# A change to a kernel

A Trainium2 kernel in Tile. Each change is traced through the code before it is run; then its result is given, and at the end why.

## The inputs

From the reference program:

~~~python
D_MODEL = 1024
BATCH = 1
SEQ = 1024
DEPTH = 1
CHUNK = 64
N_MEM = 256
MEM_HEADS = 4
MEM_HEAD_DIM = D_MODEL // MEM_HEADS
MIX_WIDTH = D_MODEL
HG_WIDTH = MIX_WIDTH // 2
HG_HEADS = 4
HG_HEAD_DIM = HG_WIDTH // HG_HEADS
SB_WIDTH = MIX_WIDTH - HG_WIDTH
SB_HEADS = 8
SB_HEAD_DIM = SB_WIDTH // SB_HEADS
SB_BLOCK = 128
D_FF = 2816
IN_COLS = 4 * HG_WIDTH + 3 * SB_WIDTH
EPS = 1e-6
kernel_name = "hybrid_hgrn2_stickbreaking_macaron_layer"
_drawn_inputs = setup_inputs
def setup_inputs(seed: int = 0) -> dict:
    key = jax.random.key(seed)
    ks = jax.random.split(key, 24)
    f32 = jnp.float32
    def w(k, shape, fan_in, gain=1.0):
        return (jax.random.normal(k, shape, f32) * (gain * fan_in ** -0.5)).astype(f32)
    def norm_gain(k, shape):
        return (1.0 + 0.02 * jax.random.normal(k, shape, f32)).astype(f32)
    return {
        "x": jax.random.normal(ks[0], (BATCH, SEQ, D_MODEL), f32),
        "mem": jax.random.normal(ks[1], (BATCH, N_MEM, D_MODEL), f32),
        "ffn1_norm": norm_gain(ks[2], (DEPTH, D_MODEL)),
        "ffn1_w_gu": w(ks[3], (DEPTH, D_MODEL, 2 * D_FF), D_MODEL),
        "ffn1_w_down": w(ks[4], (DEPTH, D_FF, D_MODEL), D_FF),
        "mix_norm": norm_gain(ks[5], (DEPTH, D_MODEL)),
        "w_in": w(ks[6], (DEPTH, D_MODEL, IN_COLS), D_MODEL),
        "hg_lb_raw": (0.5 * jax.random.normal(ks[7], (DEPTH + 1, HG_WIDTH), f32)).astype(f32),
        "hg_gnorm": norm_gain(ks[8], (DEPTH, HG_WIDTH)),
        "sb_gnorm": norm_gain(ks[9], (DEPTH, SB_WIDTH)),
        "w_out": w(ks[10], (DEPTH, MIX_WIDTH, D_MODEL), MIX_WIDTH),
        "mem_q_norm": norm_gain(ks[11], (DEPTH, D_MODEL)),
        "mem_kv_norm": norm_gain(ks[12], (DEPTH, D_MODEL)),
        "mem_w_q": w(ks[13], (DEPTH, D_MODEL, D_MODEL), D_MODEL),
        "mem_w_kv": w(ks[14], (DEPTH, D_MODEL, 2 * D_MODEL), D_MODEL),
        "mem_w_o": w(ks[15], (DEPTH, D_MODEL, D_MODEL), D_MODEL),
        "ffn2_norm": norm_gain(ks[16], (DEPTH, D_MODEL)),
        "ffn2_w_gu": w(ks[17], (DEPTH, D_MODEL, 2 * D_FF), D_MODEL),
        "ffn2_w_down": w(ks[18], (DEPTH, D_FF, D_MODEL), D_FF),
        "final_norm": norm_gain(ks[19], (D_MODEL,)),
    }
def setup_inputs(seed=0):
    import zlib
    import numpy as np
    out = dict(_drawn_inputs(seed))
    spreads = {}
    factors = {'ffn1_norm': 5.357,
     'mix_norm': 2.816,
     'hg_gnorm': 8.0,
     'sb_gnorm': 14.311,
     'mem_q_norm': 8.0,
     'mem_kv_norm': 8.0,
     'ffn2_norm': 8.0,
     'final_norm': 8.052}
    for name, (base, spread) in spreads.items():
        noise = np.random.default_rng([zlib.crc32(name.encode()), seed]).standard_normal(out[name].shape)
        drawn = base * np.exp(spread * noise) if base else spread * noise
        out[name] = __import__('jax').numpy.asarray(drawn.astype(out[name].dtype))
    for name, factor in factors.items():
        out[name] = (out[name] * factor).astype(out[name].dtype)
    return out
~~~

## The kernel

This version passes the check below. Parts that the changes do not touch are left out, as marked.

~~~python
from contextlib import ExitStack
import concourse.bass as bass
import concourse.tile as tile
from concourse import mybir
from concourse._compat import with_exitstack
F32 = mybir.dt.float32
F32R = mybir.dt.float32r
I32 = mybir.dt.int32
U32 = mybir.dt.uint32
AF = mybir.ActivationFunctionType
ALU = mybir.AluOpType
AX = mybir.AxisListType
PSUM = bass.MemoryType.PSUM
DRAM = bass.MemoryType.DRAM
P = 128
T = 1024
D = 1024
DC = D // P
H = 512
FF = 2816
FC = FF // P
# ... lines 22 to 25 left out
def hybrid_layer(ctx, tc, x, mem, ffn1_norm, ffn1_w_gu, ffn1_w_down, mix_norm, w_in, hg_lb_raw,
                 hg_gnorm, sb_gnorm, w_out, mem_q_norm, mem_kv_norm, mem_w_q, mem_w_kv, mem_w_o,
                 ffn2_norm, ffn2_w_gu, ffn2_w_down, final_norm, out):
    nc = tc.nc
    x, mem, out = x[0], mem[0], out[0]
    ffn1_w_gu, ffn1_w_down, ffn2_w_gu, ffn2_w_down = ffn1_w_gu[0], ffn1_w_down[0], ffn2_w_gu[0], ffn2_w_down[0]
    w_in, w_out, mem_w_q, mem_w_kv, mem_w_o = w_in[0], w_out[0], mem_w_q[0], mem_w_kv[0], mem_w_o[0]
    def pool(stack, name, bufs=1, space=None, side=None):
        kw = {} if space is None else {"space": space}
        if side:
            kw["side"] = side
        return stack.enter_context(tc.tile_pool(name=name, bufs=bufs, reuse_waits="tile", **kw))
    const = pool(ctx, "const")
    small = pool(ctx, "small")
    wraw = pool(ctx, "wraw", 2)
    xp = pool(ctx, "xp")
    hp = pool(ctx, "hp")
    dram = pool(ctx, "spill", 1, DRAM)
    ident = const.tile([P, P], F32, name="ident")
# ... lines 45 to 70 stand in the diff
    lb = const.tile([P, 4], F32, name="lb")
    oml = const.tile([P, 4], F32, name="oml")
    def load_gains(grow):
        for r0, v in ((GF1, ffn1_norm[0]), (GMIX, mix_norm[0]), (GMQ, mem_q_norm[0]), (GMKV, mem_kv_norm[0]),
# ... lines 75 to 81 stand in the diff
        lo = pl.tile(shape, F32R, name=tag + "l")
        nc.scalar.activation(hi, src, AF.Copy)
        nc.vector.tensor_tensor(lo, src, hi.bitcast(F32), op=ALU.subtract)
        return hi, lo
    def load_cols(pl, w, cols, width=P, k0=0, kn=DC):
        n = len(cols) * width
        raw = wraw.tile([P, kn, n], F32, name="wraw")
        wv = w.rearrange("(k p) c -> p k c", p=P)
        for i, c0 in enumerate(cols):
            nc.sync.dma_start(out=raw[:, :, i * width:(i + 1) * width], in_=wv[:, k0:k0 + kn, c0:c0 + width])
        return split(pl, "w", raw, [P, kn, n])
    def load_rows(pl, w, r0, tag="w"):
        raw = wraw.tile([P, D], F32, name="wraw")
        nc.sync.dma_start(out=raw, in_=w[r0:r0 + P, :])
        return split(pl, tag, raw, [P, D])
    def mm3(ps, lhs, rhs, start, stop):
        (lh, ll), (rh, rl) = lhs, rhs
        nc.tensor.matmul(ps, lh, rh, start=start, stop=False)
        nc.tensor.matmul(ps, lh, rl, start=False, stop=False)
        nc.tensor.matmul(ps, ll, rh, start=False, stop=stop)
    def proj_steps(ps, unit, h, order=range(DC)):
        wh, wl = unit
        for n, k in enumerate(order):
            mm3(ps, (wh[:, k, :], wl[:, k, :]), h[k], n == 0, n == DC - 1)
            yield
    def proj(ps, unit, h, order=range(DC)):
        for _ in proj_steps(ps, unit, h, order):
            pass
    def interleave(main, steps, fill, units):
        done = 0
        for i, _ in enumerate(main):
            while done < (i + 1) * units // steps:
                done += 1
# ... lines 115 to 123 stand in the diff
        nc.vector.tensor_scalar(b, ms.bitcast(I32), 1, None, op0=ALU.logical_shift_right)
        nc.vector.tensor_scalar(y.bitcast(I32), b, -1.0, RSQRT_SEED, op0=ALU.mult, op1=ALU.add)
        for _ in range(3):
            nc.vector.tensor_tensor(u, y, y, op=ALU.mult)
            nc.vector.scalar_tensor_tensor(u, u, -0.5, ms, op0=ALU.mult, op1=ALU.mult)
# ... lines 129 to 192 stand in the diff
                ps = columns(scaled, hf, c)
                g = G[:, GF1 + c:GF1 + c + 1]
                hi = hp.tile([P, H], F32R, name=f"hh{c}_{hf}")
# ... lines 196 to 202 stand in the diff
                xT[c, hf] = xp.tile([P, H], F32, name=f"x{c}_{hf}")
                if c % 2:
# ... lines 205 to 210 stand in the diff
        for r in range(2):
            nc.vector.tensor_tensor(e0[:, 4 * r:4 * r + 4], G[:, GLB + 4 * r:GLB + 4 * r + 4], mx, op=ALU.subtract)
        nc.scalar.activation(e0, e0, AF.Exp)
        nc.vector.tensor_tensor(mx, e0[:, 0:4], e0[:, 4:8], op=ALU.add)
# ... lines 215 to 221 stand in the diff
                wsl = (w[0][:, d * P:(d + 1) * P], w[1][:, d * P:(d + 1) * P])
# ... lines 223 to 276 stand in the diff
        ps = psp.tile([P, H], F32, name=tag)
        for t in range(4):
            nc.tensor.matmul(ps[:, n * t:n * (t + 1)], sq[:, t * P:(t + 1) * P], halves if pair else ones,
                             start=True, stop=True)
        y = rsqrt(ps[:, 0:4 * n], 4 * n, 1.0 / dim)
        yield
        yield
        bc = psp.tile([P, H], F32, name=tag)
        for t in range(4):
            for e in range(n):
                w = P // n
                nc.tensor.matmul(bc[e * w:(e + 1) * w, t * P:(t + 1) * P],
                                 y[:, n * t + e:n * t + e + 1].broadcast_to([P, w]), ident, start=True, stop=True)
        yield
        return bc
    def sb_proj(p, r):
        for n, c0 in (("q", 2048 + P * p), ("k", 2560 + P * p)):
# ... lines 294 to 307 stand in the diff
                    mm3(ps[:, q, :], lhs, (wh[:, k % 4, :], wl[:, k % 4, :]), k == 0, k == DC - 1)
# ... lines 309 to 331 stand in the diff
        halfway = {}
        later = []
        def z_steps(hf, e, g):
            rows = slice(64 * e, 64 * e + 64)
            for t in (2 * g, 2 * g + 1):
                width = (t + 1) * P
                carry = None
                qs = slice(t % 4 * P, t % 4 * P + P)
                qh, ql = r["q", t // 4]
                for s0 in ((0,) if width <= H else (H, 0)):
                    n = min(width - s0, H)
                    nn = max(n, 2 * P)
                    kh, kl = r["k", s0 // H]
                    z = psz.tile([P, H], F32, name="z")
                    mm3(z[:, 0:nn], (qh[rows, qs], ql[rows, qs]), (kh[rows, 0:nn], kl[rows, 0:nn]), True, True)
                    om = sbp.tile([P, H], F32, name="om", bufs=2)
                    b = b_tile()
                    nc.scalar.activation(om[:, 0:n], z[:, 0:n], AF.Sigmoid, scale=-0.125)
                    nc.scalar.activation(b[:, 0:n], z[:, 0:n], AF.Sigmoid, scale=0.125)
                    if carry is None:
                        dg = slice(n - P, n)
                        for a, fill in ((om, 1.0), (b, 0.0)):
                            nc.gpsimd.affine_select(out=a[:, dg], in_=a[:, dg], compare_op=ALU.is_gt, fill=fill,
                                                    base=0, pattern=[[-1, P]], channel_multiplier=1)
                    rev = om[:, n - 1::-1]
                    nc.vector.tensor_tensor_scan(rev, rev, rev, 1.0 if carry is None else carry,
                                                 op0=ALU.mult, op1=ALU.bypass)
                    nc.vector.tensor_tensor(b[:, 0:n - 1], b[:, 0:n - 1], om[:, 1:n], op=ALU.mult)
                    if carry is not None:
                        nc.vector.tensor_tensor(b[:, n - 1:n], b[:, n - 1:n], carry, op=ALU.mult)
# ... lines 362 to 364 left out
        def turn(hf, e, g, jj):
            diag = jj == g
            tr = pst.tile([P, H], F32, name="tr")
            offs = {2 * jj: 2 * P if diag else 0, 2 * jj + 1: 0 if diag else 2 * P}
            for j in (2 * jj, 2 * jj + 1):
                for t in (2 * g, 2 * g + 1):
# ... lines 371 to 373 left out
                    nc.tensor.transpose(tr[:, c0:c0 + P], w[hf, e, t, j // 4][:, j % 4 * P:j % 4 * P + P], ident)
            lo = P if diag else 0
            wh = sbp.tile([P, H], F32R, name="wh", bufs=2)
            wl = sbp.tile([P, H], F32R, name="wl", bufs=2)
# ... lines 378 to 380 left out
            nc.scalar.activation(wh[:, lo:H], tr[:, lo:H], AF.Copy)
            nc.vector.tensor_tensor(wl[:, lo:H], tr[:, lo:H], wh[:, lo:H].bitcast(F32), op=ALU.subtract)
            return wh, wl, offs
        def values(hf, e, g, jj, turned):
            wh, wl, offs = turned
            for j in (2 * jj, 2 * jj + 1):
                ws = slice(offs[j], offs[j] + 2 * P)
                vv = r["v", jj][:, j % 2, e * P:(e + 1) * P]
# ... lines 389 to 391 left out
        def finish_head(hf, e):
            o = halfway[hf, e]
            rows = slice(64 * e, 64 * e + 64)
            other = slice(64 - 64 * e, 128 - 64 * e)
            low = sbp.tile([P, H], F32R, name="wh", bufs=2)
            nc.scalar.activation(low[other, :], o[other, :], AF.Copy)
            yield
            nc.tensor.matmul(o, swap[other, :], low[other, :], start=False, stop=True, skip_group_check=True)
            if e == 0:
                halfway["sq", hf] = msc.tile([P, H], F32, name="sq")
                halfway["ob", hf] = msc.tile([P, H], F32, name="ob")
            sq, ob = halfway["sq", hf], halfway["ob", hf]
            nc.scalar.activation(sq[rows, :], o[rows, :], AF.Square)
            nc.scalar.activation(ob[rows, :], o[rows, :], AF.Copy, scale=G[rows, GSB + p:GSB + p + 1])
            yield
            if e == 1:
                bc = yield from head_rms(pst, "tr", sq, True, 64)
                mixed[4 + p, hf] = xp.tile([P, H], F32, name=f"x{4 + p}_{hf}")
                nc.vector.tensor_tensor(mixed[4 + p, hf], ob, bc, op=ALU.mult)
        yield from z_steps(*groups[0])
        for i, (hf, e, g) in enumerate(groups):
            if g % 2 == 0:
                halfway[hf, e] = None
            nxt = z_steps(*groups[i + 1]) if i + 1 < len(groups) else iter(())
            turned = {}
            for jj in range(g + 2):
                if jj <= g:
                    turned[jj] = turn(hf, e, g, jj)
# ... lines 420 to 422 left out
                    if next(nxt, 1) is None:
                        yield
                if jj >= 1:
                    if halfway[hf, e] is None:
                        for l in later:
                            for _ in l:
                                yield
                        later = []
                        halfway[hf, e] = pso.tile([P, H], F32, name="so")
                    values(hf, e, g, jj - 1, turned[jj - 1])
                    yield
            yield from nxt
            if g % 2:
                later.append(finish_head(hf, e))
        for l in later:
            yield from l
    SB_STEPS = 80
    def hg_proj(n, r):
# ... lines 441 to 464 stand in the diff
        sl = [slice(j * P, (j + 1) * P) for j in range(4)]
        A, tots = {}, {}
        def scores(hf):
            a = psz.tile([P, H], F32, name="z")
            k, q = r["hk", hf], r["hq", hf]
            for j in range(4):
                nc.tensor.matmul(a[:, sl[j]], k[:, sl[j]], q[:, sl[j]], start=True, stop=True)
            return a.rearrange("p (j t) -> p j t", j=4)
        for hf in range(2):
            A[hf] = hgp.tile([P, 4, P], F32, name="hA", bufs=2)
            a = scores(hf)
            q, f = r["hq", hf], r["hf", hf]
            nc.vector.tensor_tensor(A[hf], a, ident.unsqueeze(1).broadcast_to([P, 4, P]), op=ALU.mult)
            nc.vector.tensor_tensor(q, q, f, op=ALU.mult)
            tots[hf] = f
            yield
        for m in (1, 2, 4, 8, 16, 32, 64):
            for hf in range(2):
                a = scores(hf)
                nc.vector.copy_predicated(A[hf], masks[m].bitcast(U32).unsqueeze(1).broadcast_to([P, 4, P]), a)
                nb = H // (2 * m)
                tv = tots[hf].rearrange("p (b h) -> p b h", h=2)
                qv = r["hq", hf].rearrange("p (b h r) -> p b h r", h=2, r=m)[:, :, 1, :]
                kv = r["hk", hf].rearrange("p (b h r) -> p b h r", h=2, r=m)[:, :, 0, :]
                nc.vector.tensor_tensor(qv, qv, tv[:, :, 0:1].broadcast_to([P, nb, m]), op=ALU.mult)
                nc.vector.tensor_tensor(kv, kv, tv[:, :, 1:2].broadcast_to([P, nb, m]), op=ALU.mult)
                nt = r["hf", hf][:, 0:nb]
                nc.vector.tensor_tensor(nt, tv[:, :, 0], tv[:, :, 1], op=ALU.mult)
                tots[hf] = nt
                yield
        for hf in range(2):
            k = r["hk", hf]
            kt = psz.tile([P, H], F32, name="z")
            for j in range(4):
                nc.tensor.transpose(kt[:, sl[j]], k[:, sl[j]], ident)
            nc.scalar.activation(k, kt, AF.Copy)
# ... lines 501 to 503 left out
        for hf in range(2):
            o = pso.tile([P, H], F32, name="so")
            ds = psz.tile([P, H], F32, name="z")
            k, q = r["hk", hf], r["hq", hf]
            for j in range(4):
                iv = r["i", 2 * hf + j // 2][:, j % 2, :]
                nc.tensor.matmul(ds[:, sl[j]], k[:, sl[j]], iv, start=True, stop=True)
                nc.tensor.matmul(o[:, sl[j]], iv, A[hf][:, j, :], start=True, stop=state is None)
                if state is not None:
                    nc.tensor.matmul(o[:, sl[j]], state, q[:, sl[j]], start=False, stop=True)
                ns = hgp.tile([P, P], F32, name="S", bufs=2)
                if state is None:
                    nc.vector.tensor_copy(ns, ds[:, sl[j]])
                else:
                    nc.vector.scalar_tensor_tensor(ns, state, tots[hf][:, j:j + 1], ds[:, sl[j]], op0=ALU.mult, op1=ALU.add)
# ... lines 519 to 522 left out
            def post(hf, o):
                sq = msc.tile([P, H], F32, name="sq")
                nc.scalar.activation(sq, o, AF.Square)
                g = r["hg", hf]
                nc.vector.tensor_tensor(g, o, g, op=ALU.mult)
                yield
                bc = yield from head_rms(pst, "tr", sq, False, P)
                mixed[n, hf] = xp.tile([P, H], F32, name=f"x{n}_{hf}")
                nc.vector.tensor_tensor(mixed[n, hf], g, bc, op=ALU.mult)
            later.append(post(hf, o))
        for l in later:
            yield from l
    HG_STEPS = 30
    kT, vm = {}, {}
    def memory(kvp, wp, mp):
        ss = small.tile([P, 2], F32, name="ss2")
        tok = []
        mh = mp.tile([P, DC, NM], F32R, name="mh")
        ml = mp.tile([P, DC, NM], F32R, name="ml")
        for i in range(2):
            mt = mp.tile([P, D], F32, name="mt")
            nc.sync.dma_start(out=mt, in_=mem[i * P:(i + 1) * P, :])
            junk = wraw.tile([P, D], F32, name="wraw")
            nc.scalar.activation(junk, mt, AF.Square, accum_out=ss[:, i:i + 1])
            y = rsqrt(ss[:, i:i + 1], 1, 1.0 / D)
            nc.vector.tensor_scalar(mt, mt, y, None, op0=ALU.mult)
            for b in range(2):
                ps = psa.tile([P, H], F32, name="acc")
                for c in range(4):
                    nc.tensor.transpose(ps[:, c * P:(c + 1) * P], mt[:, (4 * b + c) * P:(4 * b + c + 1) * P], ident)
                for c in range(4):
                    g = G[:, GMKV + 4 * b + c:GMKV + 4 * b + c + 1]
                    dst = slice(i * P, (i + 1) * P)
                    src = ps[:, c * P:(c + 1) * P]
                    nc.scalar.activation(mh[:, 4 * b + c, dst], src, AF.Copy, scale=g)
                    nc.vector.scalar_tensor_tensor(ml[:, 4 * b + c, dst], src, g, mh[:, 4 * b + c, dst].bitcast(F32),
                                                   op0=ALU.mult, op1=ALU.subtract)
                yield
        mT = [(mh[:, c, :], ml[:, c, :]) for c in range(DC)]
        for c in range(0, DC, 2):
            ps = psa.tile([P, 2, NM], F32, name="acc")
            for i in range(2):
                unit = load_cols(wp, mem_w_kv, [(c + i) * P])
                yield from proj_steps(ps[:, i, :], unit, mT)
            kT[c // 2] = split(kvp, f"k{c // 2}", ps, [P, 2, NM])
        for c in range(4):
            units = [load_cols(wp, mem_w_kv, [D + c * NM], width=NM, k0=k0, kn=4) for k0 in (0, 4)]
            ps = psa.tile([P, 2, NM], F32, name="acc")
            for i in range(2):
                for k in range(DC):
                    wh, wl = units[k // 4]
                    mm3(ps[:, i, :], (mh[:, k, i * P:(i + 1) * P], ml[:, k, i * P:(i + 1) * P]),
                        (wh[:, k % 4, :], wl[:, k % 4, :]), k == 0, k == DC - 1)
# ... lines 576 to 578 left out
    mh_ = [[None] * DC, [None] * DC]
    def regroup(c, hf):
        hi = hp.tile([P, H], F32R, name=f"hh{c}_{hf}")
        lo = hp.tile([P, H], F32R, name=f"hl{c}_{hf}")
        nc.scalar.activation(hi, mixed[c, hf], AF.Copy)
        nc.vector.tensor_tensor(lo, mixed[c, hf], hi.bitcast(F32), op=ALU.subtract)
        mh_[hf][c] = (hi, lo)
        xT[c, hf] = xp.tile([P, H], F32, name=f"x{c}_{hf}")
        nc.sync.dma_start(out=xT[c, hf], in_=xs[c, hf])
    with ExitStack() as st:
        hgp = pool(st, "hgp", 1, side="right")
        msc = pool(st, "msc", 1, side="right")
        psa = pool(st, "psa", 3, PSUM)
        psz = pool(st, "psz", 2, PSUM)
# ... lines 593 to 600 stand in the diff
        for p in range(4):
            interleave(sb_attend(p, r), SB_STEPS, hg_proj(p, r), HG_PROJ_UNITS)
            if p < 3:
                nr = {}
                interleave(hg_attend(p, r), HG_STEPS, sb_proj(p + 1, nr), SB_PROJ_UNITS)
                r = nr
        sbs.close()
        kvs = ctx.enter_context(ExitStack())
        kvp = pool(kvs, "kvp", 1)
        kw = st.enter_context(ExitStack())
        kwp = pool(kw, "wkv", 2)
        mp = pool(kw, "mp", 1)
        def tail_fill():
            yield from memory(kvp, kwp, mp)
        for c in (4, 0, 5, 1, 6, 2, 7):
            for hf in range(2):
                regroup(c, hf)
# ... lines 618 to 631 stand in the diff
                for n, d in enumerate(ds_):
                    if hf == 0:
                        units.append(load_cols(wp, w_out, [d * P]))
# ... lines 635 to 642 stand in the diff
        pss = pool(st, "pss", 2, PSUM)
        psp = pool(st, "psp", 2, PSUM)
# ... lines 645 to 664 stand in the diff
            pr = {}
            def weights(t):
                sl = slice(t * P, (t + 1) * P)
                ps = pss.tile([P, NM], F32, name="s")
                for c in range(2):
                    qh, ql = q[n, hf][c]
                    mm3(ps, (qh[:, sl], ql[:, sl]), (kh[:, c, :], kl[:, c, :]), c == 0, c == 1)
                m = small.tile([P, 1], F32, name="cm", bufs=3)
                sm = small.tile([P, 1], F32, name="cs", bufs=3)
                pr[t] = cp.tile([P, NM], F32, name="p")
                nc.vector.reduce_max(m, ps, axis=AX.X)
                nc.vector.tensor_scalar(m, m, -0.0625, None, op0=ALU.mult)
                nc.scalar.activation(pr[t], ps, AF.Exp, bias=m, scale=0.0625, accum_out=sm)
                nc.vector.reciprocal(sm, sm)
                nc.vector.tensor_scalar(pr[t], pr[t], sm, None, op0=ALU.mult)
# ... lines 680 to 683 left out
            pt = [psp.tile([P, H], F32, name="pt") for _ in range(2)]
            for t in range(4):
                for c in range(2):
                    nc.tensor.transpose(pt[c][:, t * P:(t + 1) * P], pr[t][:, c * P:(c + 1) * P], ident)
# ... lines 688 to 691 left out
            pT = [split(fp, "f", pt[c], [P, H]) for c in range(2)]
            yield
            yield
            ov[n, hf] = []
            for v in range(2):
                ps = psq.tile([P, H], F32, name="q")
                vs = slice(v * P, (v + 1) * P)
                for c in range(2):
                    mm3(ps, (vh[:, c, vs], vl[:, c, vs]), pT[c], c == 0, c == 1)
                ov[n, hf].append(split(fp, "f", ps, [P, H]))
                yield
        def both(*gens):
            for g in gens:
                yield from g
        items = [(n, hf) for n in range(4) for hf in range(2)]
        for _ in q_proj(0, 0):
            pass
        for i, it in enumerate(items):
            fills = []
            if i + 1 < 8:
                fills.append(q_proj(*items[i + 1]))
            if i:
                fills.append(o_proj(*items[i - 1]))
# ... lines 715 to 729 stand in the diff
                for c in range(4):
                    nc.tensor.transpose(ps[:, c * P:(c + 1) * P], xT[4 * b + c, hf][:, t * P:(t + 1) * P], ident)
                ot = ap.tile([P, H], F32, name="a0h" if b else "a0l")
                if b:
                    nc.scalar.activation(ot, ps, AF.Copy, scale=y[:, t:t + 1])
                else:
# ... lines 736 to 743 stand in the diff
def kernel(**inputs):
    import numpy as np
    import concourse.bacc as bacc
    from concourse.bass_utils import run_bass_kernel_spmd
    nc = bacc.Bacc("TRN2", target_bir_lowering=False, num_devices=1)
    arrays, args = {}, []
    for name in _INS:
        a = np.ascontiguousarray(inputs[name])
        arrays[f"in_{name}_dram"] = a
        args.append(nc.dram_tensor(f"in_{name}_dram", a.shape, mybir.dt.from_np(a.dtype), kind="ExternalInput").ap())
    args.append(nc.dram_tensor("out_0_dram", (1, T, D), F32, kind="ExternalOutput").ap())
    with tile.TileContext(nc) as tc:
        hybrid_layer(tc, *args)
    r = run_bass_kernel_spmd(nc, [arrays], core_ids=[0])
    return r.results[0]["out_0_dram"]
~~~

## The check

Each version is built for the chip and then run in the instruction-level simulator with its race detector on. The run must end, and the outputs must be finite and agree with the reference within bounds. A version can fail by a data race, a semaphore race, a deadlock, NaN or inf, wrong values, a read of memory that it has not written, or a refusal by the build. The simulator fills memory that was never written with NaN and refuses most reads of bytes that still belong to an earlier tile. Tile gives a tile its slot at its first write; tiles of one tag take their slots in the order in which the code first writes them, while other ready work may be reordered; a deadlock over slots is found when the kernel is built.

## Change 1, to the kernel above

~~~diff
--- before.py
+++ after.py
@@ -45,26 +45,6 @@
     nc.gpsimd.memset(ident, 0.0)
     nc.gpsimd.affine_select(out=ident, in_=ident, compare_op=ALU.not_equal, fill=1.0, base=0,
                             pattern=[[-1, P]], channel_multiplier=1)
-    ones = const.tile([P, 1], F32, name="ones")
-    nc.gpsimd.memset(ones, 1.0)
-    halves = const.tile([P, 2], F32, name="halves")
-    nc.gpsimd.memset(halves, 0.0)
-    nc.gpsimd.memset(halves[0:64, 0:1], 1.0)
-    nc.gpsimd.memset(halves[64:128, 1:2], 1.0)
-    swap = const.tile([P, P], F32R, name="swap")
-    nc.scalar.activation(swap[:, 0:64], ident[:, 64:128], AF.Copy)
-    nc.scalar.activation(swap[:, 64:128], ident[:, 0:64], AF.Copy)
-    masks = {}
-    for m in (1, 2, 4, 8, 16, 32, 64):
-        mk = const.tile([P, P], F32, name=f"mask{m}")
-        nc.gpsimd.memset(mk, 0.0)
-        nc.gpsimd.memset(mk.rearrange("p (b h r) -> p b h r", h=2, r=m)[:, :, 1, :], 1.0)
-        nb = P // (2 * m)
-        nc.gpsimd.affine_select(out=mk, in_=mk, compare_op=ALU.is_ge, fill=0.0, base=0,
-                                pattern=[[-2 * m, nb], [0, 2 * m]], channel_multiplier=1)
-        nc.gpsimd.affine_select(out=mk, in_=mk, compare_op=ALU.is_ge, fill=0.0, base=m - 1,
-                                pattern=[[2 * m, nb], [0, 2 * m]], channel_multiplier=-1)
-        masks[m] = mk
     GF1, GMIX, GMQ, GMKV, GF2, GFIN, GHG, GSB, GLB = 0, 8, 16, 24, 32, 40, 48, 52, 56
     NG = 64
     G = const.tile([P, NG], F32, name="G")
@@ -75,7 +55,7 @@
                       (GF2, ffn2_norm[0]), (GFIN, final_norm), (GHG, hg_gnorm[0]), (GSB, sb_gnorm[0]), (GLB, hg_lb_raw[0]),
                       (GLB + 4, hg_lb_raw[1])):
             n = v.shape[0] // P
-            nc.sync.dma_start(out=grow[r0:r0 + n, :], in_=v.rearrange("(a p) -> a p", p=P))
+            nc.gpsimd.dma_start(out=grow[r0:r0 + n, :], in_=v.rearrange("(a p) -> a p", p=P))
     def split(pl, tag, src, shape=None, hi_src=None):
         shape = shape or [P, src.shape[-1]]
         hi = pl.tile(shape, F32R, name=tag + "h")
@@ -115,9 +95,9 @@
                 next(fill, None)
         for _ in fill:
             pass
-    def rsqrt(ss, n, scale):
+    def rsqrt(ss, n, scale, keep=""):
         ms = small.tile([P, n], F32, name=f"ms{n}")
-        y = small.tile([P, n], F32, name=f"y{n}", bufs=3)
+        y = small.tile([P, n], F32, name=f"y{n}{keep}", bufs=1 if keep else 3)
         u = small.tile([P, n], F32, name=f"u{n}")
         b = small.tile([P, n], I32, name=f"b{n}")
         nc.vector.tensor_scalar(ms, ss, scale, EPS, op0=ALU.mult, op1=ALU.add)
@@ -129,64 +109,67 @@
             nc.vector.scalar_tensor_tensor(y, u, 1.5, y, op0=ALU.add, op1=ALU.mult)
         return y
     xT = {}
-    def stats(hf, psn, tag, sqp):
-        acc = sqp.tile([P, H], F32, name="sqa")
-        nc.scalar.activation(acc, xT[0, hf], AF.Square)
-        for c in range(1, DC):
-            sq = sqp.tile([P, H], F32, name="sq", bufs=2)
-            nc.scalar.activation(sq, xT[c, hf], AF.Square)
-            nc.gpsimd.tensor_tensor(acc, acc, sq, op=ALU.add)
+    def arrive(c, hf, g0, sqp, acc, lift=True):
+        sq = sqp.tile([P, H], F32, name="sqa") if hf not in acc else sqp.tile([P, H], F32, name="sq", bufs=2)
+        nc.scalar.activation(sq, xT[c, hf], AF.Square)
+        if hf in acc:
+            nc.gpsimd.tensor_tensor(acc[hf], acc[hf], sq, op=ALU.add)
+        else:
+            acc[hf] = sq
+        if lift:
+            lift_chunk(c, hf, g0)
+    def lift_chunk(c, hf, g0):
+        g = G[:, g0 + c:g0 + c + 1]
+        hi = hp.tile([P, H], F32R, name=f"hh{c}_{hf}")
+        lo = hp.tile([P, H], F32R, name=f"hl{c}_{hf}")
+        nc.scalar.activation(hi, xT[c, hf], AF.Copy, scale=g)
+        nc.vector.scalar_tensor_tensor(lo, xT[c, hf], g, hi.bitcast(F32), op0=ALU.mult, op1=ALU.subtract)
+        hT[hf][c] = (hi, lo)
+    def inv_rms(hf, acc, psn, tag):
         ps = psn.tile([P, H], F32, name=tag)
         for t in range(4):
-            nc.tensor.matmul(ps[:, t:t + 1], acc[:, t * P:(t + 1) * P], ones, start=True, stop=True)
-        return rsqrt(ps[:, 0:4], 4, 1.0 / D)
-    def bcast(ps, y, n=4):
-        for t in range(n):
+            nc.tensor.matmul(ps[:, t:t + 1], acc[hf][:, t * P:(t + 1) * P], ones, start=True, stop=True)
+        return rsqrt(ps[:, 0:4], 4, 1.0 / D, f"h{hf}")
+    def spread(y, psn, tag, rp, name):
+        ps = psn.tile([P, H], F32, name=tag)
+        for t in range(4):
             nc.tensor.matmul(ps[:, t * P:(t + 1) * P], y[:, t:t + 1].broadcast_to([P, P]), ident,
                              start=True, stop=True)
-    def norm(hf, y, g0, psn, tag, sqp):
-        ps = psn.tile([P, H], F32, name=tag)
-        bcast(ps, y)
-        rs = sqp.tile([P, H], F32, name="rs")
+        rs = rp.tile([P, H], F32, name=name)
         nc.scalar.activation(rs, ps, AF.Copy)
-        h = []
-        for c in range(DC):
-            t = sqp.tile([P, H], F32, name="sq", bufs=2)
-            nc.vector.scalar_tensor_tensor(t, xT[c, hf], G[:, g0 + c:g0 + c + 1], rs, op0=ALU.mult, op1=ALU.mult)
-            hi = hp.tile([P, H], F32R, name=f"hh{c}_{hf}")
-            lo = hp.tile([P, H], F32R, name=f"hl{c}_{hf}")
-            nc.scalar.activation(hi, t, AF.Copy)
-            nc.vector.tensor_tensor(lo, t, hi.bitcast(F32), op=ALU.subtract)
-            h.append((hi, lo))
-        return h
+        return rs
+    hT = [[None] * DC, [None] * DC]
     f1 = ctx.enter_context(ExitStack())
-    f1_pools = pool(f1, "wf", 3), pool(f1, "wd", 3)
+    f1_pools = pool(f1, "wf", 3), pool(f1, "wd", 3), pool(f1, "psg", 4, PSUM)
     with ExitStack() as st:
         io = pool(st, "io", 1)
-        ps0 = pool(st, "ps0", 7, PSUM)
-        psn = pool(st, "psn0", 1, PSUM)
+        ps0 = pool(st, "ps0", 3, PSUM)
+        psn = pool(st, "psn0", 1, PSUM, "right")
         grow = io.tile([NG, P], F32, name="grow")
         tok = [io.tile([P, D], F32, name=f"xt{i}") for i in range(8)]
+        load_gains(grow)
         for i in range(8):
             (nc.sync if i % 2 == 0 else nc.scalar).dma_start(out=tok[i], in_=x[i * P:(i + 1) * P, :])
-            if i == 3:
-                load_gains(grow)
-        gp = psn.tile([P, H], F32, name="nm")
-        nc.tensor.transpose(gp[:, 0:NG], grow, ident[0:NG, 0:NG])
-        nc.vector.tensor_copy(G, gp[:, 0:NG])
         def columns(src, hf, c):
             ps = ps0.tile([P, H], F32, name="tp")
             for i in range(4):
                 nc.tensor.transpose(ps[:, i * P:(i + 1) * P], src[i][:, c * P:(c + 1) * P], ident)
             return ps
-        hcur = [[], []]
-        for hf in range(2):
-            ss = small.tile([P, 4], F32, name="ss4")
-            scaled = []
+        sums = []
+        for hf in range(2):
+            ss = small.tile([P, 4], F32, name="ss4", bufs=2)
             for i in range(4):
-                scaled.append(io.tile([P, D], F32, name="xsc", bufs=4))
-                nc.scalar.activation(scaled[i], tok[4 * hf + i], AF.Square, accum_out=ss[:, i:i + 1])
+                junk = io.tile([P, D], F32, name="xsc", bufs=4)
+                nc.scalar.activation(junk, tok[4 * hf + i], AF.Square, accum_out=ss[:, i:i + 1])
+            sums.append(ss)
+        for hf in range(2):
+            ss = sums[hf]
+            scaled = [io.tile([P, D], F32, name="xsc", bufs=4) for _ in range(4)]
             y = rsqrt(ss, 4, 1.0 / D)
+            if hf == 0:
+                gp = psn.tile([P, H], F32, name="nm")
+                nc.tensor.transpose(gp[:, 0:NG], grow, ident[0:NG, 0:NG])
+                nc.vector.tensor_copy(G, gp[:, 0:NG])
             for i in range(4):
                 nc.vector.tensor_scalar(scaled[i], tok[4 * hf + i], y[:, i:i + 1], None, op0=ALU.mult)
             for c in range(DC):
@@ -196,7 +179,7 @@
                 lo = hp.tile([P, H], F32R, name=f"hl{c}_{hf}")
                 nc.scalar.activation(hi, ps, AF.Copy, scale=g)
                 nc.vector.scalar_tensor_tensor(lo, ps, g, hi.bitcast(F32), op0=ALU.mult, op1=ALU.subtract)
-                hcur[hf].append((hi, lo))
+                hT[hf][c] = (hi, lo)
         for hf in range(2):
             for c in range(DC):
                 ps = columns(tok[4 * hf:4 * hf + 4], hf, c)
@@ -205,6 +188,26 @@
                     nc.vector.tensor_copy(xT[c, hf], ps)
                 else:
                     nc.scalar.activation(xT[c, hf], ps, AF.Copy)
+        ones = const.tile([P, 1], F32, name="ones")
+        nc.gpsimd.memset(ones, 1.0)
+        halves = const.tile([P, 2], F32, name="halves")
+        nc.gpsimd.memset(halves, 0.0)
+        nc.gpsimd.memset(halves[0:64, 0:1], 1.0)
+        nc.gpsimd.memset(halves[64:128, 1:2], 1.0)
+        swap = const.tile([P, P], F32R, name="swap")
+        nc.scalar.activation(swap[:, 0:64], ident[:, 64:128], AF.Copy)
+        nc.scalar.activation(swap[:, 64:128], ident[:, 0:64], AF.Copy)
+        masks = {}
+        for m in (1, 2, 4, 8, 16, 32, 64):
+            mk = const.tile([P, P], F32, name=f"mask{m}")
+            nc.gpsimd.memset(mk, 0.0)
+            nc.gpsimd.memset(mk.rearrange("p (b h r) -> p b h r", h=2, r=m)[:, :, 1, :], 1.0)
+            nb = P // (2 * m)
+            nc.gpsimd.affine_select(out=mk, in_=mk, compare_op=ALU.is_ge, fill=0.0, base=0,
+                                    pattern=[[-2 * m, nb], [0, 2 * m]], channel_multiplier=1)
+            nc.gpsimd.affine_select(out=mk, in_=mk, compare_op=ALU.is_ge, fill=0.0, base=m - 1,
+                                    pattern=[[2 * m, nb], [0, 2 * m]], channel_multiplier=-1)
+            masks[m] = mk
         mx = small.tile([P, 4], F32, name="lbm")
         e0 = small.tile([P, 8], F32, name="lbe")
         nc.vector.tensor_tensor(mx, G[:, GLB:GLB + 4], G[:, GLB + 4:GLB + 8], op=ALU.max)
@@ -215,7 +218,7 @@
         nc.vector.reciprocal(mx, mx)
         nc.vector.tensor_tensor(lb, e0[:, 0:4], mx, op=ALU.mult)
         nc.vector.tensor_scalar(oml, lb, -1.0, 1.0, op0=ALU.mult, op1=ALU.add)
-    def add_rows_steps(psd, group, rows, hf, scale):
+    def add_rows_steps(psd, group, rows, hf, scale, done=None):
         for d in range(DC):
             ps = psd.tile([P, H], F32, name="dn")
             for n, (a, w) in enumerate(zip(group, rows)):
@@ -223,54 +226,62 @@
                 mm3(ps, wsl, a, n == 0, n == len(group) - 1)
                 yield
             nc.vector.scalar_tensor_tensor(xT[d, hf], ps, scale, xT[d, hf], op0=ALU.mult, op1=ALU.add)
+            if done:
+                done(d, hf)
     def add_rows(*args):
         for _ in add_rows_steps(*args):
             pass
-    def swiglu(h, w_gu, w_down, pools, tail):
-        wp, dp = pools
+    def swiglu(rs, w_gu, w_down, pools, done, tail):
+        wp, dp, psg = pools
         with ExitStack() as st:
             ap = pool(st, "af", 4)
             sc = pool(st, "fsc", 2)
             sqp = pool(st, "fsq", 1)
-            psg = pool(st, "psg", 4, PSUM)
             psd = pool(st, "psd", 3, PSUM)
-            psn = pool(st, "psnf", 1, PSUM)
-            nxt = []
+            psn = pool(st, "psnf", 1, PSUM, "right")
+            acc = {}
             group = []
             for c in range(FC):
                 gate = load_cols(wp, w_gu, [c * P])
                 up = load_cols(wp, w_gu, [FF + c * P])
-                down = load_rows(wp, w_down, c * P) if c == FC - 1 else load_rows(dp, w_down, c * P, "d")
+                down = load_rows(dp, w_down, c * P, "d")
                 act = []
                 for hf in range(2):
                     ps = psg.tile([P, H], F32, name="gu")
-                    proj(ps, gate, h[hf])
+                    proj(ps, gate, hT[hf])
                     s = sc.tile([P, H], F32, name="s")
-                    nc.scalar.activation(s, ps, AF.Silu)
+                    if rs:
+                        nc.vector.tensor_tensor(s, ps, rs[hf], op=ALU.mult)
+                        nc.scalar.activation(s, s, AF.Silu)
+                        nc.gpsimd.tensor_tensor(s, s, rs[hf], op=ALU.mult)
+                    else:
+                        nc.scalar.activation(s, ps, AF.Silu)
                     act.append(s)
                 a = []
                 for hf in range(2):
                     ps = psg.tile([P, H], F32, name="gu")
-                    proj(ps, up, h[hf])
+                    proj(ps, up, hT[hf])
                     nc.vector.tensor_tensor(act[hf], act[hf], ps, op=ALU.mult)
                     a.append(split(ap, f"a{hf}", act[hf], [P, H]))
                 group.append((a, down))
-                if len(group) == (4 if c >= FC - 4 else 2):
+                if len(group) == 2:
+                    last = c == FC - 1
                     for hf in range(2):
-                        add_rows(psd, [g[0][hf] for g in group], [g[1] for g in group], hf, 0.5)
-                        if c == FC - 1:
-                            y = stats(hf, psn, "nm", sqp)
-                            nxt.append(tail(hf, y, psn, psg, ap, sqp))
+                        add_rows(psd, [g[0][hf] for g in group], [g[1] for g in group], hf, 0.5,
+                                 (lambda d, hf: done(d, hf, sqp, acc)) if last else None)
+                        if last:
+                            tail(hf, acc, psn, psg, ap)
                     group = []
-            return nxt
-    h = swiglu(hcur, ffn1_w_gu, ffn1_w_down, f1_pools,
-               lambda hf, y, psn, psg, ap, sqp: norm(hf, y, GMIX, psn, "nm", sqp))
-    f1.close()
-    xs = {}
-    for hf in range(2):
+    ys, rs = [None, None], [None, None]
+    def to_mixers(hf, acc, psn, psg, ap):
         for c in range(DC):
             xs[c, hf] = dram.tile([P, H], F32, name=f"xs{c}_{hf}")
             nc.sync.dma_start(out=xs[c, hf], in_=xT[c, hf])
+        ys[hf] = inv_rms(hf, acc, psn, "nm")
+        rs[hf] = spread(ys[hf], psn, "nm", xp, f"x3_{hf}")
+    xs = {}
+    swiglu(None, ffn1_w_gu, ffn1_w_down, f1_pools, lambda d, hf, sqp, acc: arrive(d, hf, GMIX, sqp, acc), to_mixers)
+    f1.close()
     mixed = {}
     def head_rms(psp, tag, sq, pair, dim):
         n = 2 if pair else 1
@@ -294,14 +305,15 @@
             unit = load_cols(mw, w_in, [c0])
             for hf in range(2):
                 ps = psa.tile([P, H], F32, name="acc")
-                yield from proj_steps(ps, unit, h[hf])
+                yield from proj_steps(ps, unit, hT[hf])
+                nc.vector.tensor_tensor(ps, ps, rs[hf], op=ALU.mult)
                 r[n, hf] = split(sbp, f"s{n}{hf}", ps, [P, H])
         units = [load_cols(mw, w_in, [3072 + P * p, 1024 + P * p], k0=k0, kn=4) for k0 in (0, 4)]
         for jj in range(4):
             ps = psa.tile([P, 2, 2 * P], F32, name="acc")
             for q in range(2):
                 t0 = (2 * jj + q) % 4 * P
-                hh = h[jj // 2]
+                hh = hT[jj // 2]
                 for k in range(DC):
                     wh, wl = units[k // 4]
                     lhs = (hh[k][0][:, t0:t0 + P], hh[k][1][:, t0:t0 + P])
@@ -309,23 +321,25 @@
                     if k % 2:
                         yield
             v = sbp.tile([P, 2, 2 * P], F32R, name=f"v{jj}")
-            vh = v.rearrange("p q (a b) -> p q a b", b=64)[:, :, 0::3, :]
-            vl = v.rearrange("p q (a b) -> p q a b", b=64)[:, :, 1:3, :]
-            src = ps[:, :, 0:P].rearrange("p q (e r) -> p q e r", e=2)
-            nc.scalar.activation(vh, src, AF.Copy)
-            nc.vector.tensor_tensor(vl, src, vh.bitcast(F32), op=ALU.subtract)
+            iv = hgp.tile([P, 2, P], F32, name=f"i{jj}")
+            for q in range(2):
+                y = ys[jj // 2][:, (2 * jj + q) % 4:(2 * jj + q) % 4 + 1]
+                vh = v[:, q, :].rearrange("p (a b) -> p a b", b=64)[:, 0::3, :]
+                vl = v[:, q, :].rearrange("p (a b) -> p a b", b=64)[:, 1:3, :]
+                src = ps[:, q, 0:P].rearrange("p (e r) -> p e r", e=2)
+                nc.scalar.activation(vh, src, AF.Copy, scale=y)
+                nc.vector.scalar_tensor_tensor(vl, src, y, vh.bitcast(F32), op0=ALU.mult, op1=ALU.subtract)
+                nc.scalar.activation(iv[:, q, :], ps[:, q, P:2 * P], AF.Copy, scale=y)
             r["v", jj] = v
-            iv = hgp.tile([P, 2, P], F32, name=f"i{jj}")
-            nc.scalar.activation(iv, ps[:, :, P:2 * P], AF.Copy)
             r["i", jj] = iv
     SB_PROJ_UNITS = 64
     nb_ = [0]
     def b_tile():
         nb_[0] += 1
-        n = nb_[0] % 8
+        n = nb_[0] % 6
         if n < 4:
             return sbp.tile([P, H], F32, name="b", bufs=4)
-        return xp.tile([P, H], F32, name=("x3_0", "x3_1", "x7_0", "x7_1")[n - 4])
+        return xp.tile([P, H], F32, name=("x7_0", "x7_1")[n - 4])
     def sb_attend(p, r):
         groups = [(hf, e, g) for hf in range(2) for e in range(2) for g in (2 * hf, 2 * hf + 1)]
         w = {}
@@ -441,24 +455,27 @@
         uq, uf, ug = [load_cols(mw, w_in, [c0 + P * n]) for c0 in (0, 512, 1536)]
         for hf in range(2):
             ps = psa.tile([P, H], F32, name="acc")
-            yield from proj_steps(ps, uq, h[hf])
+            yield from proj_steps(ps, uq, hT[hf])
             r["hq", hf] = hgp.tile([P, H], F32, name="hq", bufs=2)
-            nc.scalar.activation(r["hq", hf], ps, AF.Copy)
+            nc.vector.tensor_tensor(r["hq", hf], ps, rs[hf], op=ALU.mult)
         for hf in range(2):
             ps = psa.tile([P, H], F32, name="acc")
-            yield from proj_steps(ps, uf, h[hf])
+            yield from proj_steps(ps, uf, hT[hf])
             f = hgp.tile([P, H], F32, name="hf", bufs=2)
             k = hgp.tile([P, H], F32, name="hk", bufs=2)
-            nc.scalar.activation(f, ps, AF.Sigmoid)
+            nc.vector.tensor_tensor(f, ps, rs[hf], op=ALU.mult)
+            nc.scalar.activation(f, f, AF.Sigmoid)
             nc.vector.tensor_scalar(f, f, oml[:, n:n + 1], lb[:, n:n + 1], op0=ALU.mult, op1=ALU.add)
             nc.vector.tensor_scalar(k, f, -1.0, 1.0, op0=ALU.mult, op1=ALU.add)
             r["hf", hf], r["hk", hf] = f, k
         for hf in range(2):
             ps = psa.tile([P, H], F32, name="acc")
-            yield from proj_steps(ps, ug, h[hf])
+            yield from proj_steps(ps, ug, hT[hf])
             gs = hgp.tile([P, H], F32, name="hg", bufs=2)
-            nc.scalar.activation(gs, ps, AF.Sigmoid)
-            nc.vector.scalar_tensor_tensor(gs, gs, G[:, GHG + n:GHG + n + 1], ps, op0=ALU.mult, op1=ALU.mult)
+            sg = hgp.tile([P, H], F32, name="hA", bufs=2)
+            nc.vector.tensor_tensor(gs, ps, rs[hf], op=ALU.mult)
+            nc.scalar.activation(sg, gs, AF.Sigmoid)
+            nc.vector.scalar_tensor_tensor(gs, sg, G[:, GHG + n:GHG + n + 1], gs, op0=ALU.mult, op1=ALU.mult)
             r["hg", hf] = gs
     HG_PROJ_UNITS = 48
     def hg_attend(n, r):
@@ -593,8 +610,8 @@
         pst = pool(st, "pst", 2, PSUM)
         pso = pool(st, "pso", 1, PSUM)
         sbs = st.enter_context(ExitStack())
+        mw = pool(sbs, "mw", 3)
         sbp = pool(sbs, "sbp", 1)
-        mw = pool(sbs, "mw", 3)
         r = {}
         for _ in sb_proj(0, r):
             pass
@@ -618,14 +635,15 @@
         interleave(hg_attend(3, r), HG_STEPS, tail_fill(), KV_UNITS)
         kw.close()
     order = (4, 0, 5, 1, 6, 2, 7, 3)
+    crp = pool(ctx, "crp", 1, side="right")
     with ExitStack() as st:
         wp = pool(st, "wo", 3)
         sqp = pool(st, "osq", 1)
         psa = pool(st, "psw", 4, PSUM)
-        psn = pool(st, "psnw", 1, PSUM)
+        psn = pool(st, "psnw", 1, PSUM, "right")
         for hf in range(2):
             regroup(3, hf)
-        h = []
+        acc = {}
         for ds_ in ((0, 1), (2, 3, 4), (5, 6, 7)):
             units = []
             for hf in range(2):
@@ -635,8 +653,11 @@
                     ps = psa.tile([P, H], F32, name="wo")
                     proj(ps, units[n], mh_[hf], order)
                     nc.vector.tensor_tensor(xT[d, hf], xT[d, hf], ps, op=ALU.add)
+                    arrive(d, hf, GMQ, sqp, acc, False)
                 if ds_[-1] == DC - 1:
-                    h.append(norm(hf, stats(hf, psn, "nm", sqp), GMQ, psn, "nm", sqp))
+                    for c in range(DC):
+                        lift_chunk(c, hf, GMQ)
+                    rs[hf] = spread(inv_rms(hf, acc, psn, "nm"), psn, "nm", crp, f"rs{hf}")
     with ExitStack() as st:
         wp = pool(st, "wq", 4)
         psq = pool(st, "psq", 2, PSUM)
@@ -645,20 +666,30 @@
         psd = pool(st, "psdc", 2, PSUM)
         cs = st.enter_context(ExitStack())
         cp = pool(cs, "cp", 2)
-        fp = pool(cs, "fp", 8)
+        fp = pool(cs, "fp", 7)
         uq, rows, q, ov = {}, {}, {}, {}
+        acc = {}
+        class scratch:
+            @staticmethod
+            def tile(shape, dtype, name, bufs=None):
+                return fp.tile(shape, dtype, name="fh" if name == "sqa" else "fl")
+        def last_done(d, hf):
+            arrive(d, hf, GF2, scratch, acc)
+            if d == DC - 1:
+                rs[hf] = spread(inv_rms(hf, acc, psp, "pt"), psp, "pt", crp, f"rs{hf}")
         def q_proj(n, hf):
             if hf == 0:
                 uq[n] = [load_cols(wp, mem_w_q, [(2 * n + c) * P]) for c in range(2)]
             q[n, hf] = []
             for c in range(2):
                 ps = psq.tile([P, H], F32, name="q")
-                yield from proj_steps(ps, uq[n][c], h[hf])
+                yield from proj_steps(ps, uq[n][c], hT[hf])
+                nc.vector.tensor_tensor(ps, ps, rs[hf], op=ALU.mult)
                 q[n, hf].append(split(fp, "f", ps, [P, H]))
         def o_proj(n, hf):
             if hf == 0:
                 rows[n] = [load_rows(wp, mem_w_o, (2 * n + v) * P) for v in range(2)]
-            yield from add_rows_steps(psd, ov[n, hf], rows[n], hf, 1.0)
+            yield from add_rows_steps(psd, ov[n, hf], rows[n], hf, 1.0, last_done if n == 3 else None)
         def attend(n, hf):
             kh, kl = kT[n]
             vh, vl = vm[n]
@@ -715,15 +746,12 @@
             interleave(attend(*it), 12, both(*fills), 16 * len(fills))
         for _ in o_proj(*items[7]):
             pass
-        cs.close()
-        sqp = pool(st, "csq", 1)
-        h = []
-        for hf in range(2):
-            h.append(norm(hf, stats(hf, psp, "pt", sqp), GF2, psp, "pt", sqp))
     kvs.close()
-    def finish(hf, y, psn, psg, ap, sqp):
-        for c in range(DC):
-            nc.scalar.activation(xT[c, hf], xT[c, hf], AF.Copy, scale=G[:, GFIN + c:GFIN + c + 1])
+    def arrive_last(d, hf, sqp, acc):
+        arrive(d, hf, None, sqp, acc, False)
+        nc.scalar.activation(xT[d, hf], xT[d, hf], AF.Copy, scale=G[:, GFIN + d:GFIN + d + 1])
+    def finish(hf, acc, psn, psg, ap):
+        y = inv_rms(hf, acc, psn, "nm")
         for t in range(4):
             for b in range(2):
                 ps = psg.tile([P, H], F32, name="gu")
@@ -736,8 +764,8 @@
                     nc.vector.tensor_scalar(ot, ps, y[:, t:t + 1], None, op0=ALU.mult)
                 nc.sync.dma_start(out=out[hf * H + t * P:hf * H + (t + 1) * P, b * H:(b + 1) * H], in_=ot)
     with ExitStack() as f2:
-        f2_pools = pool(f2, "wf2", 3), pool(f2, "wd2", 3)
-        swiglu(h, ffn2_w_gu, ffn2_w_down, f2_pools, finish)
+        f2_pools = pool(f2, "wf2", 3), pool(f2, "wd2", 3), pool(f2, "psg2", 4, PSUM)
+        swiglu(rs, ffn2_w_gu, ffn2_w_down, f2_pools, arrive_last, finish)
 _INS = ["x", "mem", "ffn1_norm", "ffn1_w_gu", "ffn1_w_down", "mix_norm", "w_in", "hg_lb_raw", "hg_gnorm",
         "sb_gnorm", "w_out", "mem_q_norm", "mem_kv_norm", "mem_w_q", "mem_w_kv", "mem_w_o", "ffn2_norm",
         "ffn2_w_gu", "ffn2_w_down", "final_norm"]
~~~

### Trace

1. Hunks in order.
- The constants `ones`, `halves`, `swap`, `masks` move from before the gains to after the first transposes.
- `load_gains` issues from `nc.gpsimd`.
- `rsqrt` gains `keep`, with tag `y4h0`/`y4h1` and `bufs=1`.
- `stats`/`norm` become `arrive`, `lift_chunk`, `inv_rms`, `spread`; tags `sqa`, `sq`, `hh`/`hl`.
- `psg` moves into `f1_pools` (4 banks), `ps0` drops from 7 to 3, and `psn0` goes "right".
- `ss4` gets two buffers.
- `swiglu` takes `rs`, and down rows always use `dp`, in groups of two.
- `to_mixers` spills xT and puts `rs` in `x3_{hf}`.
- `sb_proj` and `hg_proj` apply `rs`/`ys` after the matmuls; `sg` uses tag `hA`.
- `b_tile` has a ring of 6, not 8.
- `mw` and `sbp` swap; `crp` is new on the right.
- The output projection calls `arrive` per chunk.
- The cross attention has `fp` at 7 buffers, `scratch`, `last_done`.
- The tail becomes `arrive_last` and `finish`.

2. Moved constants. The first reader of `ones` is `inv_rms` in ffn1's tail; `halves`, `swap` and `masks` are read in the mixers. All are written inside the `io` block before `swiglu`. `G` is written by `tensor_copy(G, gp[:, 0:NG])` before `g = G[:, GF1 + c:...]`. Closed.

3. PSUM banks. First block: psg 4 + ps0 3 + psn0 1 = 8. FFN1: 4 + 3 + 1 = 8. Mixers after `f1.close()`: 3 + 2 + 2 + 1 = 8. Output projection: 4 + 1 = 5. Cross attention: 2 + 2 + 2 + 2 = 8. FFN2: 4 + 3 + 1 = 8. Nothing exceeds eight.

4. Does the arithmetic survive the deferred norm? RMS is a per-token factor, so (xT·g)W·rs equals the old product. For FFN2, `s = ps*rs`, Silu, then `s*rs`, then times the raw up projection: silu(gate)·rs·up. That is right. `v` and `i` have tokens on partitions, and `ys[jj // 2][:, (2*jj+q) % 4]` is the matching column: jj=0,q=0 gives 0; jj=3,q=1 gives 7%4=3. The in-place `tensor_tensor(ps, ps, rs[hf])` has one PSUM and one SBUF input and 4-byte output, legal on VectorE. The added `gpsimd.tensor_tensor(s, s, rs[hf])` touches SBUF only. `arrive_last` squares before the GFIN scale. Values hold.

5. Is `x3_0` free for `rs`? `to_mixers` issues the spill of `xT[3, hf]` before `spread`, and the new tile waits for all accessors of the old one. The next owner is `mixed[3, hf]`, written in `hg_attend(3)`, after `hg_proj(3)` and `sb_proj(3)` have read `rs`. `b_tile` no longer names `x3`. Closed by that removal.

6. Six `b` tiles: groups g=2 and g=3 need four tiles each, so four current plus four next exceed six. The late tiles wait on transposes in `turn` of the current group. Those need `tr`, `wh`, `wl` and `so`, none of which needs the next group's `b`. The wait is a stall, not a cycle. Lines 362 to 364 and 420 to 422 are left out, so the exact interleave is not claimed.

7. `sg` in tag `hA`: the two tiles of `hg_attend(p-1)` have their last reads before `hg_proj(p)`, and `sg` dies at the following `scalar_tensor_tensor`. It is free before `A[hf]` is written.

8. `sqa` in the FFNs. `fsq` has bufs 1 and `arrive` takes `sqp.tile([P, H], F32, name="sqa")` with no bufs, so one slot. The last trip, c=21, runs all eight d for hf=0, then `tail(0)` with `inv_rms(0)`, the last read of `acc[0]`. Only then does hf=1 take `sqa`. One slot is enough for this order.

9. The output projection has another order. `sqp = pool(st, "osq", 1)`, and the outer loop is `for ds_ in ((0, 1), (2, 3, 4), (5, 6, 7))` with hf inside. Trips:
- ds_ (0,1), hf=0: d=0 writes `acc[0]` into the only `sqa` slot; d=1 takes a `sq` tile, call it sq(0,1), and adds it.
- ds_ (0,1), hf=1: d=0 wants `acc[1]`, again `sqa`. The slot belongs to `acc[0]`, whose last access is the matmul of `inv_rms(0)`, reached only under `if ds_[-1] == DC - 1`, after d=7 of hf=0.

10. Can reordering rescue this, with hf=0 running ahead while `acc[1]` waits? The other shared tag is `sq`, with `bufs=2`, first written in code order: sq(0,1), sq(1,1), sq(0,2), sq(0,3), sq(0,4), sq(1,2), sq(1,3), sq(1,4), sq(0,5), and so on.
- sq(1,1) gets a slot, but its reader `gpsimd.tensor_tensor(acc[1], acc[1], sq)` needs `acc[1]`, so it is stuck.
- sq(0,2), sq(0,3), sq(0,4) pass one after another through the second slot.
- sq(1,2) takes that second slot and is stuck for the same reason.
- sq(1,3) finds no slot, and sq(0,5) comes behind it in the tag's order.

11. The cycle: `acc[1]` waits for the release of `acc[0]`; that needs `inv_rms(0)`; that needs the add of sq(0,5); that is behind sq(1,3); that needs sq(1,1) or sq(1,2) released; both adds need `acc[1]`. Do the psum or weight pools break it? They are not members of the cycle. Does the old code have it? `stats` for one hf ran wholly after that hf's projections and before the other's, so one `sqa` was enough there.

12. Cross attention: `scratch` sends `sqa` to `fh` (7 slots). In attend(7), two pT, two ov and one or two acc tiles fit; `sq` goes to `fl`. In steady state the last `ov` tile has ahead of it two next q, two pT and one ov that must stay, while the previous ov is freed by `o_proj`. Seven suffice. `hh{d}_{hf}` is rewritten in `last_done` after all `q_proj` reads of that half.

13. `y4h{hf}` with one buffer: the second `inv_rms` of a half follows every read of `ys[hf]`, and each later one follows its spread. Nothing waits in a ring.

14. Space: `crp` adds 4 KiB while `fp` drops a pair of 2 KiB tiles and `rs` leaves the scratch pools; growth is small. The Trainium skill does not say how a right-side PSUM pool is placed.

15. Weighing. Steps 9 to 11 give a slot cycle from printed lines only, present on every schedule that keeps tag order, and found at build before any value or race could show. No other step yields a fault. The forecast is a deadlock over `sqa` and `sq` in pool `osq`.

Verdict before the run: it deadlocks (chance of passing: 5 in 100).

### Result

The version deadlocked.

~~~text
DeadlockException: Deadlock detected!
Tile sqa_11902 (needed by I-11903, InstActivation from kernel.py::114) is waiting for a slot of tag 'sqa' (without tag= or offset=, a tile's tag is its name) of pool 'osq' (bufs=1); all of that tag's slots are held by sqa_11839.
Tile sq_12093 (needed by I-12094, InstActivation from kernel.py::114) is waiting for a slot of tag 'sq' (without tag= or offset=, a tile's tag is its name) of pool 'osq' (bufs=2); all of that tag's slots are held by sq_11930, sq_12064.
Tile wraw_12709 (needed by I-12710, InstDMACopy from kernel.py::71) is waiting for a slot of tag 'wraw' (without tag= or offset=, a tile's tag is its name) of pool 'wraw' (bufs=2); all of that tag's slots are held by wraw_12462, wraw_12468.
If the tiles on a line above must be live at the same time, raise bufs= for their tag or give some of them another tag.
  line 783, in kernel: with tile.TileContext(nc) as tc:
~~~

## Trying a fix

Steps 9 to 11 found this fault. In pool `osq`, sqa_11902 is `acc[1]` and sqa_11839 is `acc[0]`; sq_11930, sq_12064 and the waiting sq_12093 match sq(1,1), sq(1,2) and sq(1,3). The `wraw` line is likely backed-up weight loading. Both halves need live accumulators.

~~~diff
--- before.py
+++ after.py
@@ -639,5 +639,5 @@
     with ExitStack() as st:
         wp = pool(st, "wo", 3)
-        sqp = pool(st, "osq", 1)
+        sqp = pool(st, "osq", 2)
         psa = pool(st, "psw", 4, PSUM)
         psn = pool(st, "psnw", 1, PSUM, "right")
~~~

The default of two gives `acc[0]` and `acc[1]` a slot each; `sq` already asks for two, and its adds then drain in order. `osq` grows by 2 KiB to four 2 KiB tiles, where the block has room by the printed shapes. The FFN pools keep their sizes. Cross attention and FFN2 are tight places, near 204 to 208 KiB, and a slot fault there could still have been hidden. Chance of passing: 79 in 100.

The patched version passed the check.

The run confirms that a second `sqa` slot in `osq` ends the slot cycle; the outputs agreed with the reference, and the patched version was not run on a chip. The patch cures the fault for the check and adds no order. It gives up 2 KiB per partition in that block and no part of the change. The feared slot fault did not show. The printed code shows no second place to mend.

## Why change 1 failed

The rule, from the message, is that a tile waits while all slots of its tag are held. The slots of the accumulators' tag, here the pool's default `bufs`, must therefore cover all accumulators of that tag that the caller's loop order keeps alive together, unless the scratch tag beside it, taken in code order, lets one accumulator finish while the other waits. Before the change, `stats` ran for one half in one piece and its own matmuls with `ones`, just before it returned `rsqrt`, were the last reads of `acc`, so one `sqa` was enough. In the FFN calls of `arrive`, order still protects it: half 0 finishes its `tail` before half 1 starts.

On a chip. The build stops while the instructions are being ordered, so no program exists and nothing reaches a chip.

The trace in hindsight. The forecast was right. Step 9 decided it, by setting the one `sqa` slot of `osq` against the `ds_`-outside, `hf`-inside order. Step 10 then showed why reordering cannot help, and its count fits the message: one slot of `sqa` held, two of `sq` held, a third square waiting. Step 11 has the cycle right but misplaces the old `stats`: its call for half 0 stood before only the last three projections of half 1, since those for d = 0 to 4 had already been issued. One `sqa` was enough because each call of `stats` took the tile and finished with it before the next call began. Step 6 left the exact interleave open because of omitted lines, and step 12's "Seven suffice" was a loose count. The patched version keeps the six-tile `b` ring and `fp` at 7, and it builds and runs, which settles both doubts for the simulator, along with the right-side PSUM placement in step 14.

To carry over. When a reduction over a finished tensor becomes an accumulator updated as chunks arrive, list every caller's loop order and count the accumulators alive at once against the `bufs` of their tag. Then check whether the scratch tag beside it, taken in code order, lets one accumulator finish while the other waits.
